# A change to a kernel

A Trainium2 kernel in raw Bass. Each change is traced through the code before it is run; then its result is given, and at the end why.

## The inputs

From the reference program:

~~~python
D_MODEL = 1024
BATCH = 1
SEQ = 256
DEPTH = 1
CHUNK = 64
Q_BLOCK = 128
A_HEADS = 8
A_HEAD_DIM = D_MODEL // 16
A_WIDTH = A_HEADS * A_HEAD_DIM
POOL_WINDOWS = (2, 4, 8, 16)
POOL_GROUPS = len(POOL_WINDOWS)
POOL_WIDTH = D_MODEL // 4
POOL_GROUP_DIM = POOL_WIDTH // POOL_GROUPS
CONV_WIDTH = D_MODEL // 4
CONV_K = 3
N_BRANCH = 3
MIX_WIDTH = A_WIDTH + POOL_WIDTH + CONV_WIDTH
D_FF = 4 * D_MODEL
RMS_EPS = 1e-6
NEG_INF = -1e30
IN_COLS = 3 * A_WIDTH + A_HEADS + POOL_WIDTH + 3 * CONV_WIDTH + N_BRANCH * D_MODEL
MIX_WIDTH_2 = D_MODEL
HEAD_DIM = 64
A_WIDTH_2 = D_MODEL // 4
B_WIDTH = D_MODEL // 2
C_WIDTH = D_MODEL // 4
A_HEADS_2 = A_WIDTH_2 // HEAD_DIM
B_HEADS = B_WIDTH // HEAD_DIM
C_GROUPS = C_WIDTH // HEAD_DIM
IN_COLS_2 = 2 * A_WIDTH_2 + 3 * B_WIDTH + 2 * C_WIDTH
CHUNK_2 = 128
MOBA_BLOCK = 256
MOBA_TOPK = 3
Q_BLK = 64
CONV_WIDTH_2 = 31
MEM_LEN = 256
X_HEADS = 4
X_HEAD_DIM = D_MODEL // X_HEADS
D_FF_2 = 4 * D_MODEL
EPS = 1e-6
def setup_inputs(seed=0):
    out = dict(first_inputs(seed))
    for name, value in second_inputs(seed + 1).items():
        if name != "x":
            out[name + "_2"] = value
    return out
def setup_inputs(seed=0):
    import zlib
    import numpy as np
    out = dict(_drawn_inputs(seed))
    spreads = {}
    factors = {'g_mix_post': 2.904,
     'g_ff_pre': 2.889,
     'g_ff_post': 3.222,
     'b_f': 64.0,
     'pool_scale': 2.904,
     'gate_ln_g_2': 14.076,
     'gate_ln_b_2': 35.165,
     'b_s_2': 25.903,
     'b_dw_2': 3.026,
     'conv_gn_b_2': 20.365,
     'conv_gn_g_2': 4.137,
     'post_ffn_g_2': 2.732}
    for name, (base, spread) in spreads.items():
        noise = np.random.default_rng([zlib.crc32(name.encode()), seed]).standard_normal(out[name].shape)
        drawn = base * np.exp(spread * noise) if base else spread * noise
        out[name] = __import__('jax').numpy.asarray(drawn.astype(out[name].dtype))
    for name, factor in factors.items():
        out[name] = (out[name] * factor).astype(out[name].dtype)
    return out
~~~

## The kernel

This version passes the check below. Parts that the changes do not touch are left out, as marked.

~~~python
from contextlib import ExitStack
import numpy as np
import concourse.bass as bass
import concourse.mybir as mybir
from concourse.alu_op_type import AluOpType as ALU
F32 = mybir.dt.float32
F32R = mybir.dt.float32r
ACT = mybir.ActivationFunctionType
AX = mybir.AxisListType
P = 128
D = 1024
S = 256
NT = S // P
KD = D // P
UK = 2
UN = 512
RING = 4
NEG = -1e30
EPS = 1e-6
NH, DH = 8, 64
# ... lines 21 to 23 left out
FF_STEPS = 8
FF_LEAD, FF_NEXT, FF_BANKS = (0,), (2, 6), (0, 2)
# ... lines 26 to 31 stand in the diff
ROWS = (("b_ada", 2), ("g_mix_post", 0), ("b_ada", 5), ("g_ff_post", 0))
SMALL_LOADS = 5
# ... lines 34 to 92 left out
    for c0 in (2048, 512, 1024):
# ... lines 94 to 102 left out
def ada_source(t, a):
    w = t["w_ada"][0]
    if a < ADA_FIRST:
        rows = w[bass.ds((a % RING) * UK * P, UK * P)]
# ... lines 107 to 110 left out
def as_f32(ap):
    return ap.bitcast(F32)
# ... lines 113 to 116 left out
class Count:
    def __init__(self, sem, base):
        self.sem, self.base = sem, base
    def at(self, n):
        return self.sem, self.base + n
class Shared:
    def __init__(self, new, names):
        self.sems, self.n = {name: new(name) for name in names}, dict.fromkeys(names, 0)
    def stage(self, name, per):
        base = self.n[name]
        self.n[name] += per
        return Count(self.sems[name], base)
# ... lines 129 to 139 left out
    def scaled(self, tt, n=0):
# ... lines 141 to 169 left out
class Signals:
    def __init__(self, new):
# ... lines 172 to 178 left out
        self.fl_in = new("forget_weights_in")
        self.x_in = [new("x_in0"), new("x_in1")]
        self.row_cols_in = new("row_columns_in")
        self.ada_turned, self.ada_part = new("ada_blocks_turned"), new("ada_part_sums")
# ... lines 183 to 193 stand in the diff
        self.xqt, self.ff2t = Turn(turns, False), Turn(turns, False, by_tile=True)
        posts = Shared(new, Post.NAMES)
# ... lines 196 to 201 left out
        self.att1, self.att2, self.cross = Attention(attentions), Attention(attentions), Attention(attentions)
        self.mem_keys_hi, self.mem_keys, self.mem_values = new("mem_keys_hi"), new("mem_keys"), new("mem_values")
        self.value_hi, self.value_lo, self.prob_lo = new("mem_value_hi"), new("mem_value_lo"), new("cross_prob_lo")
        self.x_turned, self.v_part, self.v_sum = new("x_turned_out"), new("v_part"), new("v_sum")
        self.mix_cols_ps, self.mix_cols = new("mix_cols_ps"), new("mix_cols")
# ... lines 207 to 213 stand in the diff
        self.conv_in, self.conv_tap = new("conv_in"), new("conv_tap")
        self.mixers_ps, self.mixers_hi, self.mixers_br = new("mixers_ps"), new("mixers_hi"), new("mixers_br")
# ... lines 216 to 236 left out
class Memory:
    def __init__(self, nc, ctx):
        def sb(name, shape, dt=F32):
            return ctx.enter_context(nc.sbuf_tensor(name, [P] + shape, dt))
# ... lines 241 to 243 left out
        with nc.sbuf_tensor("ada_ring", [P, 2, UK, UN], F32) as ada_raw, nc.sbuf_tensor("ada_acc", [P, 4, UN], F32) as acc:
# ... lines 245 to 248 left out
        with nc.sbuf_tensor("h_f32", [P, KD, S], F32) as h_f32:
# ... lines 250 to 255 left out
        with nc.sbuf_tensor("mem_k", [P, KD, S], F32) as mem_k:
            spare_k = mem_k[:, :, :]
        self.mem_k_hi = sb("mem_k_hi", [KD, S], F32R)
        with nc.sbuf_tensor("mem_v", [P, NT, D], F32) as mem_v:
            self.mem_v = mem_v[:, :, :]
        self.value_lo = sb("mem_v_lo", [NT, D], F32R)
        gates = self.gates = sb("gates", [3 * KD, S])
        with nc.sbuf_tensor("q_T", [P, 4, S], F32) as q_T, nc.sbuf_tensor("k_T", [P, 4, S], F32) as k_T:
# ... lines 264 to 266 left out
        self.v_tok = sb("v_tok", [NT, NH * DH])
        mix = self.mix = sb("mix", [KD, S])
        soft = sb("softmax", [2, 384])
        with nc.sbuf_tensor("prob_T", [P, 2, 512], F32) as prob_T:
            probT = prob_T[:, :, :]
        self.cross_pT_hi = sb("cross_prob_T_hi", [2, 512], F32R)
        self.rows = sb("post_rows", [2, D])
        with nc.sbuf_tensor("ada_blocks_turned", [P, D], F32) as ada_turned:
# ... lines 275 to 277 left out
        self.row_cols = sb("row_columns", [2, 2, BLOCK])
        self.fold = sb("block_fold", [P])
# ... lines 280 to 286 stand in the diff
        self.half = sb("minus_half", [KD])
        self.adacol = sb("ada_cols", [32])
        self.silu_c = sb("silu_c", [KD])
        stat = self.stat = sb("stat", [32])
# ... lines 291 to 304 stand in the diff
        self.banks = ctx.enter_context(nc.psum_tensor("bank", [P, 8, UN], F32))
        self.bank = [self.banks[:, b, :] for b in range(8)]
        def floats(a, b):
            return gates[:, a:b].rearrange("p a s -> p (a s)").rearrange("p (e c) -> p e c", e=2)
        def two_units(buf):
            return buf.rearrange("p a b -> p (a b)").rearrange("p (r k n) -> p r k n", k=UK, n=UN)
        spare = [two_units(spare_k), two_units(self.mem_v[:, :, :])]
        self.ada_raw = [ada_raw[:, 0], ada_raw[:, 1], spare[0][:, 0], spare[0][:, 1], spare[1][:, 0], spare[1][:, 1]]
        self.mem = mix[:, :, :].rearrange("p a s -> p (a s)").rearrange("p (a d) -> p a d", a=NT)
        self.norm = gates[:, 0:8].rearrange("p a s -> p (a s)").rearrange("p (a d) -> p a d", a=NT)
# ... lines 315 to 328 stand in the diff
        self.conv_y2, self.conv_sq = mix[:, 4:6], pair(mix, 6)
        self.u_T, self.vg = mix[:, 0:2], mix[:, 2:4]
        self.ya = gates[:, 18:20]
# ... lines 332 to 334 left out
        self.soft1 = [soft] * 4
# ... lines 336 to 338 left out
        self.cross_prob = [gates[:, a:a + 2] for a in (16, 18, 8, 10)]
# ... lines 340 to 363 left out
    def then(self, ins):
        self.mark(ins)
        self.wait()
def parts():
    return [(e, tt, c0, c1) for e in range(2) for tt, (c0, c1) in enumerate(CUTS)]
def sp_program(nc, t, out, m, s):
    sp = nc.sync
    units = unit_sources(t)
    def load(u):
        if u >= RING:
            sp.wait_ge(s.lo_done, u - (RING - 1))
        tall = MEM_KE <= u < FF1 or MEM_K1 <= u < GELU2
        sp.dma_start(m.tall(m.raw, u) if tall else m.raw[:, m.slot(u)], units[u]).then_inc(s.raw_in[m.slot(u)], DMA)
    def load_ada(a):
        slot = ada_slot(a)
        if ada_before(a) is not None:
            sp.wait_ge(s.ada_used, ada_before(a) + 1)
            if ada_before(a) == ADA_DIRECT[0]:
                sp.wait_ge(s.mix_cols_ps, 1)
        dst = m.ada_raw[slot]
        for i, src in enumerate(ada_source(t, a)):
            sp.dma_start(dst[:, :, i * S:i * S + S] if a < ADA_FIRST else dst.rearrange("p k n -> p (k n)"),
                         src).then_inc(s.ada_in[slot], DMA)
    for tt in range(NT):
        sp.dma_start(m.x[:, tt, :], t["x"][0][tt * P:tt * P + P, :]).then_inc(s.x_in[tt], DMA)
# ... lines 389 to 392 left out
    for q in range(1, RING):
# ... lines 394 to 400 left out
        load(u + 3)
        load_ada(a + 3)
# ... lines 403 to 408 stand in the diff
    for tt in range(NT):
        for n in range(2):
            cs = slice(n * UN, n * UN + UN)
            sp.wait_ge(*s.post_ff2.x.at(2 * tt + n + 1))
            sp.dma_start(out[0][tt * P:tt * P + P, cs], m.x[:, tt, cs]).then_inc(s.out_done, DMA)
    sp.wait_ge(s.out_done, 2 * NT * DMA)
def act_program(nc, t, m, s):
    act = nc.scalar
    own = Own(act, s.act_own)
    bank, cols, stat, mix, gates = m.bank, m.cols, m.stat, m.mix, m.gates
    def hi(u):
        if u >= UNITS:
            return
        act.wait_ge(s.raw_in[m.slot(u)], (u // RING + 1) * DMA)
        if u >= RING:
            act.wait_ge(s.used, u - (RING - 1))
        act.copy(m.hi[:, m.slot(u)], m.raw[:, m.slot(u)]).then_inc(s.hi_done, 1)
    def after(u):
        hi(u + RING)
    def square_sum(turn, tt, src, junk=m.junk):
        act.activation(junk, src[:, tt, :], ACT.Square, accum_out=stat[:, tt:tt + 1]).then_inc(turn.squares.sem, 1)
# ... lines 430 to 434 left out
    def gain_hi(turn, gain, dst, pairs=range(KD // 2), ps=m.chunk_ps, single=None):
        for b in pairs:
            act.wait_ge(*turn.turned.at(b + 1))
            for k in (2 * b, 2 * b + 1):
                if b == single and k % 2:
                    act.wait_ge(*turn.lo.at(k))
                act.activation(dst[:, k, :], ps(k), ACT.Copy, scale=gain[:, k:k + 1]).then_inc(turn.hi.sem, 1)
# ... lines 442 to 448 left out
        for dst, done in ((m.h_hi, turn.hi), (m.h_f32, turn.made)):
            act.activation(dst[:, k, :], src, ACT.Identity, bias=m.adacol[:, k:k + 1],
                           scale=m.adacol[:, 8 + k:9 + k]).then_inc(done.sem, 1)
    def take_half(u_end, b, dst, sem):
        act.wait_ge(s.used, u_end)
        act.copy(dst, bank[b][:, :]).then_inc(sem, 1)
    def take_hi(u_end, b0, dst, sem):
        act.wait_ge(s.used, u_end)
        for i in range(2):
            act.copy(pair(dst, 2 * i), bank[b0 + i][:, :]).then_inc(sem, 1)
    def take_values(u_end, b0, n):
        act.wait_ge(s.used, u_end)
        for i in range(2):
            act.copy(m.mem_v[:, i, n * UN:n * UN + UN], bank[b0 + i][:, :]).then_inc(s.mem_values, 1)
    def load_row(dst, name, sem, c0=0):
        act.dma_start(dst, t[name][0:1, c0:c0 + D].broadcast_to([P, D])).then_inc(sem, DMA)
# ... lines 465 to 471 left out
        for tt in range(NT):
# ... lines 473 to 476 left out
        for e, tt, c0, c1 in parts():
# ... lines 478 to 484 left out
        for e, tt, c0, c1 in parts():
# ... lines 486 to 488 left out
    def take_both(a, g, b, turned):
        act.wait_ge(*a.turned.at(g + 1))
        act.copy(turned, m.banks[:, b:b + 2, 0:384]).then_inc(a.probT.sem, 1)
    def attended_hi(a, g, b, tile, n=1):
        act.wait_ge(*a.out.at(g + 1))
        act.copy(m.br_hi[:, tile:tile + n].rearrange("p a s -> p (a s)"), bank[b][:, 0:n * S]).then_inc(a.br_hi.sem, 1)
    act.dma_start(cols[:, :], t["columns"]).then_inc(s.cols_in, DMA)
    act.wait_ge(s.cols_in, DMA)
    act.activation(m.silu_c[:, :], cols[:, 0:KD], ACT.Silu).then_inc(s.silu_ok, 1)
    for tt in range(NT):
        act.wait_ge(s.x_in[tt], DMA)
        square_sum(s.xm, tt, m.x)
    for tt in range(NT):
        scale_rows(s.xm, tt, m.x, m.norm)
    for b in (1, 2, 3):
        act.wait_ge(*s.xm.turned.at(b + 1))
        act.copy(pair(m.h_f32, 2 * b), bank[4 + b][:, :]).then_inc(s.x_turned, 1)
    hi(0)
    def affine_quarter(q):
        act.wait_ge(s.mix_cols, 2 * q + 2)
        act.wait_ge(s.x_turned, q)
        for k in (UK * q, UK * q + 1):
            affine(s.xm, k, m.h_f32[:, k, :])
# ... lines 512 to 515 left out
    for q in range(RING - 1):
# ... lines 517 to 521 left out
        act.copy(m.v_more[q - 1] if q else m.v_tok[:, 0, :], bank[4 if q else 7][:, :]).then_inc(s.v_part, 1)
        hi(u + 3)
# ... lines 524 to 542 stand in the diff
    act.activation(m.fl_exp, m.fl_exp, ACT.Ln, bias=1.0).then_inc(s.fl_ln, 1)
# ... lines 544 to 549 stand in the diff
        act.wait_ge(s.ada_used, a)
        act.wait_ge(s.mix_cols_ps, RING)
# ... lines 552 to 554 left out
    def attention1(step):
        for g, at in enumerate(ATT1_AT):
            if step == at + 1:
                exponentials(s.att1, g, m.soft1[g])
            if step == at + 2:
                normalize(s.att1, g, m.soft1[g])
            if step == at + 4:
                take_both(s.att1, g, 6, m.turned1[g])
# ... lines 563 to 571 left out
    for c in range(6):
        for j in range(RING):
# ... lines 574 to 595 left out
            if i == 13:
# ... lines 597 to 601 left out
                act.copy(m.br_hi[:, 6:8, :], m.conv_y1).then_inc(s.mixers_hi, 1)
                act.dma_start(m.mem, t["mem_2"][0].rearrange("(a p) d -> p a d", p=P)).then_inc(s.mem_in, DMA)
    def merged_hi(n):
        for i in range(2):
            act.wait_ge(s.merged_turned, 2 * n + i + 1)
            act.copy(two(m.h_hi, 4 * n + 2 * i), m.merged_ps(n, i)).then_inc(s.merged_hi, 1)
    for j in range(2 * RING):
        after(BRANCH + j)
        if j < NT:
            if j == 0:
                act.wait_ge(s.mem_in, DMA)
                act.wait_ge(*s.att1.scores.at(4))
# ... lines 614 to 642 left out
    act.copy(pair(m.mem_k_hi, 4), bank[2][:, :]).then_inc(s.mem_keys_hi, 1)
    load_row(m.rows[:, 0, :], "post_mix_g_2", s.post_mix_row_in)
    def feed_forward(f, post, beside=None):
        def hidden_hi(j, w2_end, tile0):
            if w2_end is not None:
                act.wait_ge(s.used, w2_end)
            for i in range(2):
                act.wait_ge(*f.squared.at(2 * j + i + 1))
                act.copy(pair(m.br_hi, tile0 + 2 * i), pair(m.hid, 2 * i)).then_inc(f.hi.sem, 1)
# ... lines 652 to 710 left out
    for tt in range(NT):
# ... lines 712 to 725 left out
    for u0, dst, sem, b0 in ((Q2, m.qT, s.q2_out, 2), (K2, m.kT, s.k2_out, 0)):
# ... lines 727 to 800 left out
        for tt in range(NT):
# ... lines 802 to 814 left out
        for tt in range(NT):
# ... lines 816 to 878 left out
def dve_program(nc, m, s):
    dve = nc.vector
    own = Own(dve, s.dve_own)
    bank, cols, stat, mix, gates = m.bank, m.cols, m.stat, m.mix, m.gates
# ... lines 883 to 889 left out
    def ada():
# ... lines 891 to 902 left out
        if k == 0:
            dve.wait_ge(s.ada_in[slot], loads * DMA)
# ... lines 905 to 933 left out
    def gain_lo(turn, gain, dst_hi, dst_lo, pairs=range(KD // 2), ps=m.chunk_ps, single=None):
# ... lines 935 to 940 left out
    def shifted(turn, gain, shift, k):
        if k % 2 == 0:
            dve.wait_ge(*turn.hi.at(k + 2))
        dve.tensor_scalar(m.h_f32[:, k, :], m.chunk_ps(k), gain[:, k:k + 1], shift[:, k:k + 1], ALU.mult,
                          ALU.add).then_inc(turn.made.sem, 1)
# ... lines 946 to 952 left out
    def take_half(u_end, b, dst, sem):
        dve.wait_ge(s.used, u_end)
        dve.tensor_copy(dst, bank[b][:, :]).then_inc(sem, 1)
    def take_lo(hi_done, b0, hi, dst, sem, n=0):
        for i in range(2):
            dve.wait_ge(hi_done, n + i + 1)
            dve.tensor_tensor(pair(dst, 2 * i), bank[b0 + i][:, :], as_f32(pair(hi, 2 * i)), ALU.subtract).then_inc(sem, 1)
    def keys_lo(n, k):
        dve.wait_ge(s.mem_keys_hi, n + 1)
        dve.tensor_tensor(pair(m.mem_k_lo, k), bank[2][:, :], as_f32(pair(m.mem_k_hi, k)), ALU.subtract).then_inc(s.mem_keys, 1)
# ... lines 963 to 968 left out
    def ada_sum(n):
        dve.wait_ge(s.ada_turned, n + 1)
        dve.tensor_reduce(m.ada_part[:, n, :], m.ada_turned[:, :].rearrange("p (j c) -> p j c", c=BLOCK), AX.X,
                          ALU.add).then_inc(s.ada_part, 1)
    def folded_columns(b, c0, at, b_at, gain=None):
        for a in range(P // BLOCK):
            rows = slice(a * BLOCK, a * BLOCK + BLOCK)
            src = bank[b][rows, c0:c0 + BLOCK].rearrange("p (k a) -> p k a", a=P // BLOCK)[:, :, a]
# ... lines 977 to 979 left out
        else:
            own.then(ins)
            dst = m.adacol[:, at:at + KD]
            dve.scalar_tensor_tensor(out=dst, in0=dst, scalar=1.0, in1=cols[:, gain:gain + KD], op0=ALU.add,
                                     op1=ALU.mult).then_inc(s.ff_cols, 1)
    def folded_row(b, n, i):
        dve.wait_ge(s.row_folded, i + 1)
        dve.wait_ge(s.row_cols_in, DMA)
        part = m.ada_part[:, n, :]
        dve.tensor_tensor(part, bank[b][:, 0:BLOCK], m.row_cols[:, i, 0, :], ALU.add).then_inc(s.gate_row, 1)
        dve.wait_ge(s.gate_row, 3 * i + 1)
        dve.tensor_tensor(part, part, m.row_cols[:, i, 1, :], ALU.mult).then_inc(s.gate_row, 1)
    def spread_row(n, i):
        dve.wait_ge(s.gate_row, 3 * i + 2)
        dve.transpose(m.rows[:, i, :].rearrange("p (j c) -> p j c", c=BLOCK),
                      m.ada_part[:, n, :].unsqueeze(2).to_broadcast([P, BLOCK, BLOCK])).then_inc(s.gate_row, 1)
    def post_scale(post, n, tt, b, row, factor=None):
# ... lines 997 to 1004 left out
    def post_add(post, tt, width):
        dve.wait_ge(*post.scaled.at(post.nth(1, tt)))
        dve.wait_ge(*post.rstd.at(tt + 1))
        for n in range(D // width):
            cs = slice(n * width, n * width + width)
            dve.scalar_tensor_tensor(out=m.x[:, tt, cs], in0=m.norm[:, tt, cs], scalar=stat[:, 28 + tt:29 + tt],
                                     in1=m.x[:, tt, cs], op0=ALU.mult, op1=ALU.add).then_inc(post.x.sem, 1)
    def take_scores(a, g, b0, b1, soft, forget):
        dve.wait_ge(*a.scores.at(g + 1))
        mx, negmx, _ = m.pair_stats(g)
        for e, tt, c0, c1 in parts():
# ... lines 1016 to 1024 stand in the diff
                                               op0=ALU.mult, op1=ALU.add)
        ins.then_inc(a.logits.sem, 1)
        dve.wait_ge(*a.logits.at(g + 1))
        for e, tt, c0, c1 in parts():
            i = 2 * e + tt
            ins = dve.tensor_reduce(mx[:, i:i + 1], soft[:, e, c0:c1], AX.X, ALU.max)
# ... lines 1031 to 1036 left out
    def attended_lo(a, g, b, tile, n=1):
        dve.wait_ge(*a.br_hi.at(g + 1))
        flat = slice(tile, tile + n)
        dve.tensor_tensor(m.br_lo[:, flat].rearrange("p a s -> p (a s)"), bank[b][:, 0:n * S],
                          as_f32(m.br_hi[:, flat].rearrange("p a s -> p (a s)")), ALU.subtract).then_inc(a.br.sem, 1)
    def split_to_branch(src, tile, n, done):
        ks = slice(tile, tile + n)
        own.then(dve.tensor_copy(m.br_hi[:, ks, :], src))
        dve.tensor_tensor(m.br_lo[:, ks, :], src, as_f32(m.br_hi[:, ks, :]), ALU.subtract).then_inc(done, 1)
    dve.wait_ge(s.cols_in, DMA)
    dve.wait_ge(s.silu_ok, 1)
    def first_columns(chunk, b, done_ps, done):
# ... lines 1049 to 1051 left out
        dve.tensor_tensor(both_rows(m.adacol, 0), bank[b][:, 0:2 * P:P], both_rows(cols, B_ADA), ALU.add).then_inc(done, 1)
        dve.wait_ge(done, 1)
        scale = m.adacol[:, 8 + chunk:9 + chunk]
        dve.scalar_tensor_tensor(out=scale, in0=scale, scalar=1.0, in1=cols[:, G_MIX + chunk:G_MIX + chunk + 1],
                                 op0=ALU.add, op1=ALU.mult).then_inc(done, 1)
    def norm_columns(q, b):
# ... lines 1058 to 1060 left out
        dve.tensor_tensor(quarter(m.adacol, 0), bank[b][:, 0:4].rearrange("p (a b) -> p a b", b=2),
                          quarter(cols, B_ADA), ALU.add).then_inc(s.mix_cols, 1)
        dve.wait_ge(s.mix_cols, 2 * q + 1)
        scale = m.adacol[:, 8 + 2 * q:10 + 2 * q]
        dve.scalar_tensor_tensor(out=scale, in0=scale, scalar=1.0, in1=cols[:, G_MIX + 2 * q:G_MIX + 2 * q + 2],
                                 op0=ALU.add, op1=ALU.mult).then_inc(s.mix_cols, 1)
    def add_values(q):
# ... lines 1068 to 1073 left out
        dve.tensor_tensor(v, v, m.v_more[q - 1] if q < RING - 1 else bank[4][:, :], ALU.add).then_inc(s.v_sum, 1)
# ... lines 1075 to 1078 left out
    dve.tensor_tensor(m.lo[:, 0, 0, :], m.raw[:, 0, 0, :], as_f32(m.hi[:, 0, 0, :]), ALU.subtract).then_inc(s.lo_first, 1)
    first_columns(1, 0, s.mix_cols_ps, s.mix_cols)
    dve.tensor_tensor(m.lo[:, 0, 1, :], m.raw[:, 0, 1, :], as_f32(m.hi[:, 0, 1, :]), ALU.subtract).then_inc(s.lo_done, 1)
# ... lines 1082 to 1086 left out
    for q in range(RING - 1):
# ... lines 1088 to 1098 left out
            if q < RING - 2:
                ada()
# ... lines 1101 to 1114 stand in the diff
    dve.tensor_copy(m.v_tok[:, 1, :], bank[5][:, :]).then_inc(s.v_sum, 1)
    after(11)
    after(12)
# ... lines 1118 to 1124 stand in the diff
    dve.wait_ge(s.fl_sum, 2)
    dve.tensor_tensor(m.fl_z, m.fl_z, bank[4][rows, 0:S], ALU.add).then_inc(s.fl_sum, 1)
    dve.wait_ge(s.fl_sum, 3)
# ... lines 1128 to 1131 left out
    take_half(16, 7, pair(mix, 2), s.mixA_out)
    dve.wait_ge(s.fl_ln, 1)
# ... lines 1134 to 1143 stand in the diff
            dve.wait_ge(s.cum_ps, 1)
# ... lines 1145 to 1153 stand in the diff
    def attended1(step):
        for g, at in enumerate(ATT1_AT):
            if step == at + 5:
                attended_lo(s.att1, g, 6, g)
# ... lines 1158 to 1190 left out
    for n in range(2):
        for br, (units, banks) in enumerate(zip(((0, 1), (2,), (3,)), BRANCH_BANKS[n])):
            for j in units:
                u = BRANCH + RING * n + j
                if j == units[-1]:
# ... lines 1196 to 1201 left out
                    for i in range(2 if br else 0):
# ... lines 1203 to 1206 left out
                        dve.tensor_tensor(acc, acc, pair(gates, KD * br + 4 * n + 2 * i),
                                          ALU.add).then_inc(s.merged_sum if br == 2 else s.merged_two, 1)
# ... lines 1209 to 1251 left out
    dve.wait_ge(s.small_in, SMALL_LOADS * DMA)
    for tile in range(2):
        row = m.bs_row[:, tile, :]
        ins = dve.scalar_tensor_tensor(out=row, in0=bank[3][:, tile * P:tile * P + P],
                                       scalar=cols[:, C_LNB + tile:C_LNB + tile + 1], in1=row, op0=ALU.mult, op1=ALU.add)
# ... lines 1257 to 1338 left out
    for tt in range(NT):
# ... lines 1340 to 1376 left out
        for tt in range(NT):
# ... lines 1378 to 1460 left out
    for tt in range(NT):
# ... lines 1462 to 1471 left out
        for tt in range(NT):
# ... lines 1473 to 1480 left out
        for tt in range(NT):
# ... lines 1482 to 1524 left out
    dve.wait_ge(s.post_x_row_in, DMA)
# ... lines 1526 to 1528 left out
    def tile_low(tt, chunks):
        dve.wait_ge(s.tile_hi, KD * tt + chunks[-1] + 1)
        tok = slice(tt * P, tt * P + P)
        for k in chunks:
            dve.scalar_tensor_tensor(out=m.h_lo[:, k, tok], in0=m.tile_ps(tt, k), scalar=cols[:, G_FF2 + k:G_FF2 + k + 1],
                                     in1=as_f32(m.h_hi[:, k, tok]), op0=ALU.mult, op1=ALU.subtract).then_inc(s.tile_lo, 1)
    for tt in range(NT):
# ... lines 1536 to 1548 left out
    dve.wait_ge(s.post_ff_row_in, DMA)
    feed_forward(s.ff2, s.post_ff2, m.rows[:, 0, :], UN)
def pool_program(nc, t, m, s):
    pool = nc.gpsimd
    own = Own(pool, s.pool_own)
    stat, mix, gates, cols = m.stat, m.mix, m.gates, m.cols
    def then_sem(ins, sem, n):
        ins.then_inc(sem, 1)
        pool.wait_ge(sem, n)
# ... lines 1558 to 1562 left out
        ins = rstd(stat[:, tt:tt + 1], stat[:, 2 + tt:3 + tt], stat[:, 4 + tt:5 + tt], D)
# ... lines 1564 to 1566 left out
        for tt in range(NT):
# ... lines 1568 to 1572 left out
    def post_half(post, tt, c=1.0 / D):
# ... lines 1574 to 1576 left out
    def post_rstd(post, tt, c=1.0 / D):
        pool.wait_ge(*post.squares.at(post.nth(1, tt)))
        dst = stat[:, 28 + tt:29 + tt]
        own.then(pool.tensor_scalar(stat[:, 26 + tt:27 + tt], stat[:, 21 + 2 * tt:22 + 2 * tt], c,
                                    stat[:, 24 + tt:25 + tt], ALU.mult, ALU.add))
        ins = pool.tensor_tensor(dst, stat[:, 26 + tt:27 + tt], m.half[:, 0:1], ALU.pow)
# ... lines 1583 to 1585 left out
        for tt in range(NT):
            post_half(post, tt)
        for tt in range(NT):
            post_rstd(post, tt)
    own.then(pool.memset(m.ident[:, :], 0.0))
    then_sem(pool.affine_select(out=m.ident[:, :], in_=m.ident[:, :], compare_op=ALU.not_equal, fill=1.0, base=0,
                                pattern=[[-1, P]], channel_multiplier=1), s.ident_ok, 1)
    own.then(pool.memset(m.half[:, :], -0.5))
    then_sem(pool.memset(m.ones[:, :], 1.0), s.ones_ok, 1)
# ... lines 1595 to 1609 stand in the diff
    for a in (2, 3):
# ... lines 1611 to 1618 stand in the diff
    own.then(pool.memset(m.wpool[:, :, :], 0.0))
    own.then(pool.iota(m.cnt16[:, 2, :], pattern=[[1, 16]], base=1, channel_multiplier=0,
                       allow_small_or_imprecise_dtypes=True))
    for g, w in enumerate(WINDOWS):
# ... lines 1623 to 1625 left out
    then_sem(pool.memset(m.pad_u[:, :, :], 0.0), s.consts_ok, 1)
    pool.wait_ge(s.used, 3 * RING - 1)
# ... lines 1628 to 1635 stand in the diff
        c = 64 * (g % 2)
        pool.dma_start(m.wpool[c:c + 64, g // 2, c:c + 64], t["w_pool"][0][g]).then_inc(s.wpool_in, DMA)
    pool.wait_ge(s.fl_ps, 1)
    load_small(m.ws_T[:, :, :], t["w_s_T"])
# ... lines 1640 to 1645 stand in the diff
    for tile in range(2):
        own.then(pool.memset(m.win_a[:, 0:padw], 0.0))
        own.then(pool.memset(m.win_b[:, 0:padw], 0.0))
        own.then(pool.tensor_copy(m.pad_u[:, tile, padw:padw + S], mix[:, tile, :]))
        src = m.pad_u[:, tile, 0:padw + S]
        bufs = (m.win_a, m.win_b)
        for step in range(2 * tile + 2):
            shift = 2 ** step
            rows = slice(64, P) if step == 2 * tile + 1 else slice(0, P)
            dst = bufs[step % 2]
            own.then(pool.tensor_tensor(dst[rows, shift:padw + S], src[rows, shift:padw + S],
                                        src[rows, 0:padw + S - shift], ALU.add))
            if step == 2 * tile:
                low = dst
            src = dst
        for rows, buf in ((slice(0, 64), low), (slice(64, P), src)):
            own.then(pool.tensor_tensor(m.pooled[rows, tile, :], buf[rows, padw:padw + S], m.rcount[rows, tile, :],
                                        ALU.mult))
            ins = pool.tensor_tensor(m.pooled[rows, tile, :], m.pooled[rows, tile, :], mix[rows, tile, :], ALU.subtract)
            if tile == 1 and buf is src:
# ... lines 1666 to 1671 stand in the diff
             s.conv_in, 1)
    y = m.conv_y1
    for k in range(1, TAPS3):
        pool.wait_ge(s.conv_tap, k + 1)
        own.then(pool.tensor_tensor(y, y, m.conv_taps[k], ALU.add))
    then_sem(pool.tensor_tensor(y, y, mix[:, 4:6, :], ALU.mult), s.conv_ok, 1)
    norm_rows(s.mem)
    for tt in range(NT):
        post_half(s.post1, tt)
    for tt in range(NT):
        post_rstd(s.post1, tt)
        norm_tile(s.ff1t, tt)
    then_sem(pool.memset(m.pad_u[:, :, 0:TAPS31 - 1], 0.0), s.pad_zero, 1)
# ... lines 1685 to 1688 left out
    then_sem(rstd(var, m.gate_stat[:, 4:6], m.gate_stat[:, 6:8], 1), s.gate_rstd, 1)
    pool.wait_ge(s.conv_var, 1)
    then_sem(rstd(stat[:, 8:16], stat[:, 8:16], stat[:, 16:24], 1), s.conv_rstd, 1)
    post_rstds(s.post2)
    norm_both(s.xqt)
    then_sem(pool.tensor_scalar(m.r_logit, m.r_token, 1.0 / 16, 1.0, ALU.mult, ALU.mult), s.r_logit, 1)
    for tt in range(NT):
# ... lines 1696 to 1698 left out
    then_sem(pool.tensor_tensor(m.r2, m.r_token, m.r_token, ALU.mult), s.r2_ok, 1)
    own.then(pool.tensor_tensor(m.r4, m.r2, m.r2, ALU.mult))
    own.then(pool.tensor_scalar(m.r4, m.r4, 1.0 / D, 1.0, ALU.mult, ALU.mult))
    for tt in range(NT):
        post_half(s.post_ff2, tt, m.r4[:, tt:tt + 1])
        post_rstd(s.post_ff2, tt, m.r4[:, tt:tt + 1])
def pe_program(nc, m, s):
    pe = nc.tensor
    bank, mix = m.bank, m.mix
# ... lines 1708 to 1716 left out
    def lead_features(u, k0, x_hi, x_lo, banks, first, last, turn):
        pe.wait_ge(s.lo_done, u + 1)
        slot = m.slot(u)
        for k in range(UK):
            pe.wait_ge(*turn.hi.at(k0 + k + 1))
            for f in range(4):
                fc = slice(f * P, f * P + P)
                out = bank[banks[f // 2]][:, (f % 2) * S:(f % 2) * S + S]
                pe.matmul(out, m.hi[:, slot, k, fc], x_hi[:, k0 + k, :], start=first and k == 0 and f % 2 == 0, stop=False,
                          skip_group_check=True)
# ... lines 1727 to 1734 left out
    def lead_tokens(u, k0, x_hi, x_lo, outs, first, last, turn, claims):
        pe.wait_ge(s.hi_done, u + 1)
        slot = m.slot(u)
        for k in range(UK):
            pe.wait_ge(*turn.hi.at(k0 + k + 1))
            for tt in reversed(range(NT)):
# ... lines 1741 to 1743 left out
                pe.matmul(outs[tt], x_hi[:, k0 + k, tok], m.hi[:, slot, k, :], start=first[tt] and k == 0, stop=False,
                          skip_group_check=True)
            pe.wait_ge(*((s.lo_first, 1) if u == k == 0 else (s.lo_done, u + 1)))
            for tt in reversed(range(NT)):
                tok = slice(tt * P, tt * P + P)
                pe.matmul(outs[tt], x_hi[:, k0 + k, tok], m.lo[:, slot, k, :], start=False, stop=False,
                          skip_group_check=True)
# ... lines 1751 to 1772 left out
    def unit_features(u, k0, x_hi, x_lo, banks, first, last, tiles=4, beside=None):
# ... lines 1774 to 1827 left out
    def transposes(turn, src, tt, chunks, ps=m.chunk_ps):
# ... lines 1829 to 1832 left out
    def turn_normed(turn, ahead=None):
        claim(4, 5, 6, 7)
        for tt in range(NT):
# ... lines 1836 to 1843 left out
        for tt in range(NT):
# ... lines 1845 to 1857 left out
    def memory_slab(u, n, b0, after=None, beside=None):
# ... lines 1859 to 1872 left out
    pe.wait_ge(s.ident_ok, 1)
    pe.wait_ge(s.ones_ok, 1)
    pe.wait_ge(s.x_in[0], DMA)
# ... lines 1876 to 1890 left out
                norm_columns(q, 4)
        return beside
# ... lines 1893 to 1899 stand in the diff
        mm.then_inc(s.fl_ps, 1)
        free[4] = s.fl_sum, 3
    def cumulative():
        claim(6)
        pe.wait_ge(s.cum_rows, 1)
        for tt in range(NT):
            ins = pe.transpose(bank[6][:, tt * NH:tt * NH + NH], m.cum_rows[0:NH, tt * P:tt * P + P], m.ident[0:NH, 0:NH])
        ins.then_inc(s.cum_ps, 1)
        free[6] = s.cum_out, 1
    def first_sums(b, chunk, w, rhs, first, last):
        for i in range(2):
            c = (2 * i + chunk) * P
            mm = pe.matmul(bank[b][:, i * P:i * P + P], w[:, c:c + P], rhs, start=first and i == 0, stop=last,
                           skip_group_check=True)
# ... lines 1914 to 1916 left out
    pe.wait_ge(s.silu_ok, 1)
    pe.wait_ge(s.ada_in[a], 2 * DMA)
# ... lines 1919 to 1942 left out
                free[0] = free[1] = s.q_out, 2
# ... lines 1944 to 1966 stand in the diff
        for e in range(2):
            for c in range(0, 3 * P, P):
                ins = pe.transpose(bank[banks[e]][:, c:c + P], soft[:, e, c:c + P], m.ident[:, :])
        ins.then_inc(a.turned.sem, 1)
        free[banks[0]] = free[banks[1]] = a.probT.at(g + 1)
    def attend(a, g, b, turned):
        claim(b)
        pe.wait_ge(*a.probT.at(g + 1))
        for e in range(2):
            vc = slice((2 * g + e) * DH, (2 * g + e) * DH + DH)
# ... lines 1977 to 1983 left out
    def beside1(step):
        here = ATT1_AT.index(step) if step in ATT1_AT else None
        turn = ATT1_AT.index(step - 5) if step - 5 in ATT1_AT else None
        turned = ATT1_AT.index(step - 6) if step - 6 in ATT1_AT else None
        if here is None and turn is None and turned is None:
            return None
        def beside(i):
            if turned is not None and i == (1 if turned == 2 else 0):
                if turned == 0:
                    pe.wait_ge(s.v_sum, 4)
# ... lines 1994 to 2011 stand in the diff
            claim(FOLD_BANK)
            pe.wait_ge(s.consts_ok, 1)
# ... lines 2014 to 2029 left out
    for c in range(6):
        b0 = 2 * ((c + 1) % 2)
        claim(b0, b0 + 1)
        for j in range(RING):
# ... lines 2034 to 2037 left out
            if i == 13:
                claim(7)
                pe.wait_ge(s.pooled, 1)
                pe.wait_ge(s.wpool_in, 4 * DMA)
# ... lines 2042 to 2059 left out
    for n in range(2):
        for br, (units, banks) in enumerate(zip(((0, 1), (2,), (3,)), BRANCH_BANKS[n])):
            claim(*banks)
            if n == 0 and br == 0:
                pe.wait_ge(*s.att1.br.at(4))
# ... lines 2065 to 2090 left out
    for tt in range(NT):
# ... lines 2092 to 2099 left out
    for n, tt in BY_HALF:
# ... lines 2101 to 2107 left out
    def first_slab_by_tile(u0, turn):
        def product(tt, k, x, w, start=False, stop=False):
            return pe.matmul(bank[tt][:, :], x[:, k, tt * P:tt * P + P], w[:, m.slot(u0 + k // UK), k % UK, :], start=start,
                             stop=stop, skip_group_check=True)
        def rounded(tt, chunks, w):
            pe.wait_ge(s.hi_done if w is m.hi else s.lo_done, u0 + chunks[0] // UK + 1)
# ... lines 2114 to 2199 left out
        for n, tt in BY_HALF:
# ... lines 2201 to 2257 left out
    def gate_mix():
# ... lines 2259 to 2261 left out
        for h in range(4):
            for tt in range(NT):
                c0 = (h // 2) * S + tt * P
# ... lines 2265 to 2353 left out
    def cross_scores(h):
# ... lines 2355 to 2358 left out
        for tt in range(NT):
# ... lines 2360 to 2364 left out
        mm.then_inc(s.cross.scores.sem, 1)
        free[b] = s.cross.exp.at(h + 1)
    def cross_turn(h):
        claim(6)
        pe.wait_ge(*s.cross.prob.at(h + 1))
        for kt in range(NT):
            for tt in range(NT):
                c0 = kt * S + tt * P
# ... lines 2373 to 2420 left out
    def turn_tile(tt, n):
        pe.wait_ge(*s.post_x.x.at(2 * tt + n + 1))
        for k in range(4 * n, 4 * n + 4):
            ins = pe.transpose(m.tile_ps(tt, k), m.x[:, tt, k * P:k * P + P], m.ident[:, :])
        ins.then_inc(s.tile_turned, 1)
    for tt in range(NT):
        for i, (n, k) in list(enumerate(XO_ORDER))[XO_AHEAD:]:
# ... lines 2428 to 2435 left out
                mm.then_inc(s.post_x.ahead.sem, 1)
    for n, tt in BY_HALF:
# ... lines 2438 to 2443 stand in the diff
        sp_program(nc, t, out, m, s)
        act_program(nc, t, m, s)
# ... lines 2446 to 2448 left out
_INS = ["x", "c", "w_ada", "b_ada", "g_mix_pre", "g_mix_post", "g_ff_pre", "g_ff_post", "w_in", "b_f", "w_pool",
# ... lines 2450 to 2475 left out
~~~

## The check

Each version is built for the chip and then run in the instruction-level simulator with its race detector on. The run must end, and the outputs must be finite and agree with the reference within bounds. A version can fail by a data race, a semaphore race, a deadlock, NaN or inf, wrong values, a read of memory that it has not written, or a refusal by the build. The simulator fills memory that was never written with NaN and refuses most reads of bytes that still belong to an earlier tile.

## Change 1, to the kernel above

~~~diff
--- before.py
+++ after.py
@@ -26,6 +26,7 @@
 CUTS = ((0, P), (P, P + S))
 DMA = 16
 FL_LO = 32
+KEYS_AFTER = 22
 BLOCK = 32
 FOLD_BANK = 7
 GATE_M, FF_SHIFT, FF_SCALE, GATE_F = range(4)
@@ -183,11 +184,11 @@
         self.post_mix_row_in, self.post_x_row_in, self.post_ff_row_in = (
             new("post_mix_row_in"), new("post_x_row_in"), new("post_ff_row_in"))
         self.out_done = new("out_done")
-        self.ident_ok, self.mask_ok, self.dist_ok, self.consts_ok, self.wsT_ok, self.pad_zero = (
-            new("ident_ok"), new("mask_ok"), new("dist_ok"), new("consts_ok"), new("wsT_ok"), new("pad_zero"))
+        self.ident_ok, self.dist_ok, self.consts_ok, self.wsT_ok, self.pad_zero = (
+            new("ident_ok"), new("dist_ok"), new("consts_ok"), new("wsT_ok"), new("pad_zero"))
         self.lo_first, self.first_cols_ps, self.first_cols = new("lo_first"), new("first_cols_ps"), new("first_cols")
         self.ones_ok = new("ones_ok")
-        self.silu_ok, self.pick_ok, self.rcount_ok = new("silu_ok"), new("pick_ok"), new("rcount_ok")
+        self.silu_ok, self.rcount_ok = new("silu_ok"), new("rcount_ok")
         turns = Shared(new, Turn.NAMES)
         self.xm, self.mem = Turn(turns, True, made=KD), Turn(turns, True)
         self.ff1t, self.in2t = Turn(turns, True, halves=(1, 2), made=KD), Turn(turns, True)
@@ -207,7 +208,8 @@
         self.q_out, self.k_out = new("q_out"), new("k_out")
         self.fl_split, self.fl_ps, self.fl_sum, self.fl_neg, self.fl_ln, self.cum_rows = (
             new("w_fl_split"), new("fl_ps"), new("fl_sum"), new("fl_neg"), new("fl_ln"), new("cum_rows"))
-        self.cum_ps, self.cum_out, self.key_sums = new("cum_ps"), new("cum_out"), new("cum_by_keys")
+        self.cum_ps, self.cum_out = new("cum_ps"), new("cum_out")
+        self.keys_out, self.keys_in, self.keys_masked = new("key_sums_out"), new("key_sums_in"), new("key_sums_masked")
         self.row_folded, self.gate_row = new("row_folded"), new("gate_rows_made")
         self.mixA_out, self.mixB_out = new("mixA_out"), new("mixB_out")
         self.pooled, self.conv_ok = new("pooled"), new("conv_ok")
@@ -280,7 +282,6 @@
         self.pad_u = sb("pad_u", [2, 30 + S])
         self.ident = sb("ident", [P])
         self.ones = sb("ones", [P])
-        self.mask = sb("mask", [S])
         self.dist = sb("neg_dist", [S])
         self.blockmean = sb("block_mean", [P])
         self.cols = sb("vector_columns", [N_COLS])
@@ -291,14 +292,11 @@
         att = self.att = sb("softmax_stats", [48])
         self.stats6 = sb("bn_stats", [2, 6])
         self.w_fl = sb("w_fl", [KD, NH])
-        self.key_sums = sb("cum_by_keys", [S], F32R)
-        self.low_rows = sb("minus_one_in_low_rows", [1])
-        self.pick = sb("head_picker", [NH], F32R)
         self.cum8 = sb("cum_log_f_8", [NT, NH])
         self.bf_col = sb("b_f_column", [1])
         self.rcount = sb("pool_rcount", [2, S])
         self.wpool = sb("w_pool_blocks", [2, P])
-        with nc.sbuf_tensor("w_fl_parts", [P, KD, FL_LO + 2 * NH], F32R) as fl_parts:
+        with nc.sbuf_tensor("w_fl_parts", [P, KD, FL_LO + NH], F32R) as fl_parts:
             self.fl_parts = fl_parts[:, :, :]
         self.ws_T = sb("w_s_T", [4, P])
         self.bs_row = sb("b_s_rows", [2, P])
@@ -315,14 +313,14 @@
         self.junk = gates[:, 20:24].rearrange("p a s -> p (a s)")
         self.win_a = gates[:, 12:14].rearrange("p a s -> p (a s)")
         self.win_b = gates[:, 14:16].rearrange("p a s -> p (a s)")
-        rows = slice(0, 2 * NH)
+        rows = slice(0, NH)
         self.fl_exp, self.fl_z, self.fl_part, self.fl_relu = (gates[rows, a, :] for a in (16, 21, 22, 23))
         self.cum_plain, self.cum_rows = self.fl_part, self.fl_z
-        self.key_round = gates[:, 17, :].bitcast(F32R)
         self.pooled = gates[:, 18:20]
         self.conv_y1 = gates[:, 16:18]
         self.conv_taps = [gates[:, 16:18], gates[:, 12:14], gates[:, 14:16]]
         self.cnt16 = att[:, :].rearrange("p (a w) -> p a w", w=16)
+        self.key_sums = self.rows[:, 1, :].rearrange("p (h c) -> p h c", c=P), self.h_f32
         self.r_token = stat[:, 4:6]
         self.v_more = [pair(gates, 8), pair(gates, 10)]
         self.hid = self.h_f32[:, 0:4]
@@ -403,6 +401,9 @@
         load(u + 4)
     for u in range(ADA_FIRST - RING + 1, UNITS):
         load(u)
+        if u == KEYS_AFTER:
+            sp.wait_ge(s.keys_out, DMA)
+            sp.dma_start(m.key_sums[1], t["key_sums"].unsqueeze(0).broadcast_to([P, NH, S])).then_inc(s.keys_in, DMA)
         for a in range(ADA_FIRST, ADA_UNITS):
             if ada_at(a) == u + 1:
                 load_ada(a)
@@ -524,19 +525,16 @@
         hi(u + 4)
         affine_quarter(q + 1)
         hi(u + 5)
-    fl_twice = m.w_fl[:, :, :].unsqueeze(2).to_broadcast([P, KD, 2, NH])
-    def fl_pairs(c):
-        return m.fl_parts[:, :, c:c + 2 * NH].rearrange("p k (a h) -> p k a h", a=2)
     act.wait_ge(s.consts_ok, 1)
-    act.wait_ge(s.fl_in, 3 * DMA)
-    act.copy(fl_pairs(0), fl_twice).then_inc(s.fl_split, 1)
+    act.wait_ge(s.fl_in, 2 * DMA)
+    act.copy(m.fl_parts[:, :, 0:NH], m.w_fl[:, :, :]).then_inc(s.fl_split, 1)
     for u in range(10, 13):
         after(u)
     take_half(14, 0, pair(m.qT, 0), s.q_out)
     after(13)
     take_half(15, 2, pair(m.kT, 0), s.k_out)
     act.wait_ge(s.fl_ps, 1)
-    act.copy(m.fl_part, bank[4][FL_LO:FL_LO + 2 * NH, 0:S]).then_inc(s.fl_sum, 1)
+    act.copy(m.fl_part, bank[4][FL_LO:FL_LO + NH, 0:S]).then_inc(s.fl_sum, 1)
     after(14)
     act.wait_ge(s.fl_neg, 1)
     own.then(act.activation(m.fl_exp, m.fl_exp, ACT.Exp))
@@ -544,6 +542,8 @@
     take_half(16, 6, pair(mix, 0), s.mixA_out)
     act.dma_start(m.row_cols[:, :, :, :], t["row_columns"]).then_inc(s.row_cols_in, DMA)
     after(15)
+    act.wait_ge(s.cum_rows, 1)
+    act.dma_start(t["key_sums"], m.cum_rows).then_inc(s.keys_out, DMA)
     def ada_begin():
         a = ADA_FIRST
         act.wait_ge(s.ada_in[ada_slot(a)], ada_loads(a) * DMA)
@@ -1016,9 +1016,9 @@
             src = bank[b1 if e else b0][:, c0:c1]
             keys = slice(P, S) if tt == 0 else slice(0, S)
             if forget:
-                ins = dve.scalar_tensor_tensor(out=soft[:, e, c0:c1], in0=src,
-                                               scalar=m.cum8[:, tt, 2 * g + e:2 * g + e + 1], in1=m.mask[:, keys],
-                                               op0=ALU.add, op1=ALU.add)
+                head = 2 * g + e
+                ins = dve.scalar_tensor_tensor(out=soft[:, e, c0:c1], in0=src, scalar=m.cum8[:, tt, head:head + 1],
+                                               in1=m.key_sums[tt][:, head, :], op0=ALU.add, op1=ALU.add)
             else:
                 slope = 2.0 ** (-8.0 * (2 * g + e + 1) / NH)
                 ins = dve.scalar_tensor_tensor(out=soft[:, e, c0:c1], in0=m.dist[:, keys], scalar=8.0 * slope, in1=src,
@@ -1101,14 +1101,10 @@
         lo(u + 5)
     dve.wait_ge(s.consts_ok, 1)
     dve.wait_ge(s.ident_ok, 1)
-    dve.tensor_tensor(m.pick[0:2 * NH, :], m.ident[0:2 * NH, 0:NH], m.ident[0:2 * NH, NH:2 * NH],
-                      ALU.add).then_inc(s.pick_ok, 1)
     dve.reciprocal(m.rcount[:, :, 0:16], m.cnt16[:, 0:2, :]).then_inc(s.rcount_ok, 1)
     after(10)
     dve.wait_ge(s.fl_split, 1)
-    dve.tensor_tensor(m.fl_parts[:, :, FL_LO:FL_LO + 2 * NH].rearrange("p k (a h) -> p k a h", a=2),
-                      m.w_fl[:, :, :].unsqueeze(2).to_broadcast([P, KD, 2, NH]),
-                      as_f32(m.fl_parts[:, :, 0:2 * NH]).rearrange("p k (a h) -> p k a h", a=2),
+    dve.tensor_tensor(m.fl_parts[:, :, FL_LO:FL_LO + NH], m.w_fl[:, :, :], as_f32(m.fl_parts[:, :, 0:NH]),
                       ALU.subtract).then_inc(s.fl_split, 1)
     for q in (1, 2, 3):
         add_values(q)
@@ -1118,7 +1114,7 @@
     take_half(14, 1, pair(m.qT, 2), s.q_out)
     after(13)
     take_half(15, 3, pair(m.kT, 2), s.k_out)
-    rows = slice(0, 2 * NH)
+    rows = slice(0, NH)
     dve.wait_ge(s.fl_sum, 1)
     dve.scalar_tensor_tensor(out=m.fl_z, in0=bank[4][rows, S:2 * S], scalar=m.bf_col[rows, :], in1=m.fl_part, op0=ALU.add,
                              op1=ALU.add).then_inc(s.fl_sum, 1)
@@ -1134,10 +1130,6 @@
     dve.wait_ge(s.fl_neg, 2)
     own.then(dve.tensor_tensor_scan(m.cum_plain, m.fl_relu, m.fl_exp, 0.0, ALU.add, ALU.add))
     dve.tensor_scalar(m.cum_rows, m.cum_plain, 8.0, None, ALU.mult).then_inc(s.cum_rows, 1)
-    dve.wait_ge(s.cum_rows, 1)
-    own.then(dve.tensor_copy(m.key_round[rows, :], m.cum_rows))
-    dve.scalar_tensor_tensor(out=m.key_sums[rows, :], in0=as_f32(m.key_round[rows, :]), scalar=m.low_rows[rows, :],
-                             in1=m.cum_rows, op0=ALU.mult, op1=ALU.add).then_inc(s.key_sums, 1)
     after(15)
     def attention1(step):
         if step == 1:
@@ -1145,9 +1137,9 @@
             dve.tensor_scalar(m.cum8[:, :, :].rearrange("p a h -> p (a h)"), bank[6][:, 0:2 * NH], -1.0, None,
                               ALU.mult).then_inc(s.cum_out, 1)
             dve.wait_ge(s.cum_out, 1)
-            dve.wait_ge(s.mask_ok, 1)
         for g, at in enumerate(ATT1_AT):
             if step == at:
+                dve.wait_ge(s.keys_masked, 2)
                 take_scores(s.att1, g, 4, 5, m.soft1[g], True)
             if step == at + 2:
                 reciprocals(s.att1, g)
@@ -1595,15 +1587,10 @@
     norm_rows(s.xm)
     def load_small(dst, src):
         pool.dma_start(dst, src).then_inc(s.small_in, DMA)
-    own.then(pool.memset(m.mask[:, :], 0.0))
-    then_sem(pool.affine_select(out=m.mask[:, :], in_=m.mask[:, :], compare_op=ALU.is_ge, fill=8 * NEG, base=P,
-                                pattern=[[-1, S]], channel_multiplier=1), s.mask_ok, 1)
     own.then(pool.iota(m.dist[:, :], pattern=[[1, S]], base=-P, channel_multiplier=-1,
                        allow_small_or_imprecise_dtypes=True))
     then_sem(pool.affine_select(out=m.dist[:, :], in_=m.dist[:, :], compare_op=ALU.is_ge, fill=NEG, base=P,
                                 pattern=[[-1, S]], channel_multiplier=1), s.dist_ok, 1)
-    own.then(pool.memset(as_f32(m.pick[:, :]), 0.0))
-    own.then(pool.memset(as_f32(m.key_sums[:, :]), 0.0))
     own.then(pool.memset(as_f32(m.fl_parts), 0.0))
     block = m.fold[:, 0:BLOCK]
     own.then(pool.tensor_tensor(block, m.ident[:, 0:BLOCK], m.ident[:, BLOCK:2 * BLOCK], ALU.add))
@@ -1611,8 +1598,6 @@
         own.then(pool.tensor_tensor(block, block, m.ident[:, a * BLOCK:a * BLOCK + BLOCK], ALU.add))
     for a in (1, 2, 3):
         own.then(pool.tensor_copy(m.fold[:, a * BLOCK:a * BLOCK + BLOCK], block))
-    own.then(pool.memset(m.low_rows[:, :], -1.0))
-    own.then(pool.memset(m.low_rows[0:NH, :], 0.0))
     own.then(pool.memset(m.blockmean[:, :], 0.0))
     own.then(pool.memset(m.blockmean[0:64, 0:64], 1.0 / 64))
     own.then(pool.memset(m.blockmean[64:128, 64:128], 1.0 / 64))
@@ -1628,8 +1613,7 @@
     fl_at = 3 * NH * DH
     pool.dma_start(m.w_fl[:, :, :], t["w_in"][0][:, fl_at:fl_at + NH].rearrange("(k p) n -> p k n",
                                                                                 p=P)).then_inc(s.fl_in, DMA)
-    for i in range(2):
-        pool.dma_start(m.bf_col[i * NH:i * NH + NH, :], t["b_f"][0:1, :].rearrange("o h -> h o")).then_inc(s.fl_in, DMA)
+    pool.dma_start(m.bf_col[0:NH, :], t["b_f"][0:1, :].rearrange("o h -> h o")).then_inc(s.fl_in, DMA)
     for h in range(4):
         load_small(m.bs_row[64 * (h % 2):64 * (h % 2) + 64, h // 2, :], t["b_s_2"][0][h:h + 1, :].broadcast_to([64, P]))
     for g in range(4):
@@ -1640,6 +1624,11 @@
     pool.wait_ge(s.small_in, SMALL_LOADS * DMA)
     then_sem(pool.affine_select(out=m.ws_T[:, :, :], in_=m.ws_T[:, :, :], compare_op=ALU.is_ge, fill=0.0, base=0,
                                 pattern=[[0, 4], [1, P]], channel_multiplier=-1), s.wsT_ok, 1)
+    def mask_keys():
+        pool.wait_ge(s.keys_in, DMA)
+        for i, dst in enumerate((m.key_sums[0], m.key_sums[1][:, :, P:S])):
+            then_sem(pool.affine_select(out=dst, in_=m.key_sums[1][:, :, i * P:i * P + P], compare_op=ALU.is_ge, fill=8 * NEG,
+                                        base=0, pattern=[[0, NH], [-1, P]], channel_multiplier=1), s.keys_masked, i + 1)
     pool.wait_ge(s.mixA_out, 2)
     pool.wait_ge(s.rcount_ok, 1)
     padw = 16
@@ -1666,6 +1655,8 @@
                 then_sem(ins, s.pooled, 1)
             else:
                 own.then(ins)
+            if tile == 0 and buf is low:
+                mask_keys()
     pool.wait_ge(s.mixB_out, 2)
     own.then(pool.memset(m.pad_u[:, :, 0:TAPS3 - 1], 0.0))
     then_sem(pool.tensor_tensor(m.pad_u[:, :, TAPS3 - 1:TAPS3 - 1 + S], mix[:, 6:8, :], mix[:, 2:4, :], ALU.mult),
@@ -1893,7 +1884,7 @@
     def forget_logits():
         claim(4)
         pe.wait_ge(s.fl_split, 2)
-        rows = slice(0, FL_LO + 2 * NH)
+        rows = slice(0, FL_LO + NH)
         for k in range(KD):
             mm = pe.matmul(bank[4][rows, :], m.fl_parts[:, k, :], m.h_both[:, k].rearrange("p a s -> p (a s)"),
                            start=k == 0, stop=k == KD - 1)
@@ -1944,23 +1935,13 @@
     free[5] = s.v_sum, 4
     free[2] = free[3] = s.k_out, 2
     free[6] = free[7] = s.mixA_out, 2
-    def scores(a, g, banks, forget=False):
+    def scores(a, g, banks):
         for e, tt, c0, c1 in parts():
             rows = slice(64 * e, 64 * e + 64)
             mm = pe.matmul(bank[banks[e]][:, c0:c1], m.qT[rows, g, tt * P:tt * P + P], m.kT[rows, g, 0:c1 - c0],
-                           start=tt == 0, stop=not forget, skip_group_check=True)
-        if not forget:
-            scored(a, g, banks, mm)
-    def scored(a, g, banks, mm):
+                           start=tt == 0, stop=True, skip_group_check=True)
         mm.then_inc(a.scores.sem, 1)
         free[banks[0]] = free[banks[1]] = a.logits.at(g + 1)
-    def add_sums(a, g, banks, i):
-        e, tt, c0, c1 = parts()[i]
-        head = 2 * g + e
-        mm = pe.matmul(bank[banks[e]][:, c0:c1], m.pick[:, head:head + 1].to_broadcast([P, P]),
-                       m.key_sums[:, 0:c1 - c0], start=False, stop=True, skip_group_check=True)
-        if i == 3:
-            scored(a, g, banks, mm)
     def turn_prob(a, g, banks, soft):
         claim(*banks)
         pe.wait_ge(*a.prob.at(g + 1))
@@ -1994,18 +1975,12 @@
                 attend(s.att1, turned, 6, m.turned1[turned])
             if i == 1 and turn is not None:
                 turn_prob(s.att1, turn, (6, 7), m.soft1[turn])
-            if here is None:
-                return
-            if i == 0:
+            if here is not None and i == (0 if turn is None else 1):
                 claim(4, 5)
                 if here == 0:
                     pe.wait_ge(s.q_out, 2)
                     pe.wait_ge(s.k_out, 2)
-                    pe.wait_ge(s.key_sums, 1)
-                    pe.wait_ge(s.pick_ok, 1)
-                scores(s.att1, here, (4, 5), True)
-            if i < 4:
-                add_sums(s.att1, here, (4, 5), i)
+                scores(s.att1, here, (4, 5))
         return beside
     def fold_gate(i):
         if i == 0:
@@ -2438,6 +2413,7 @@
         free[2 * n + tt] = s.post_x.scaled.at(s.post_x.nth(n, tt))
     feed_forward(s.ff2, s.ff2t, s.post_ff2, turn=turn_tile)
 def build(nc, t, out):
+    t["key_sums"] = nc.dram_tensor("key_sums_out", (NH, S), F32, kind="Internal").ap()
     with ExitStack() as ctx:
         s = Signals(lambda name: ctx.enter_context(nc.semaphore(name)))
         m = Memory(nc, ctx)
~~~

### Trace

1. The hunks in the diff's order:
 - `KEYS_AFTER = 22` is new.
 - Semaphores `mask_ok`, `pick_ok` and `key_sums` go; `keys_out`, `keys_in` and `keys_masked` come.
 - SBUF tensors `mask`, `key_sums` (F32R), `low_rows` and `pick` go, and `fl_parts` narrows from 48 to 40 columns.
 - Forget rows shrink from 16 partitions to 8, `key_round` goes, and `m.key_sums` becomes a pair of views: `rows[:, 1]` as [P, 8, 128] and `h_f32` [P, 8, 256].
 - SP, after load 22, reads DRAM `key_sums` broadcast into `h_f32`.
 - ACT splits 8 columns, waits `fl_in` at 2*DMA, copies bank 4 partitions 32 to 39, and stores `cum_rows` to DRAM after `after(15)`.
 - DVE loses `pick`, `key_round` and `key_sums`; `take_scores` adds `m.key_sums[tt]`; a `keys_masked` wait is added.
 - Pool loses the mask and pick setup and one bias load, and gains `mask_keys`.
 - PE loses `add_sums`, scores close with `stop=True`, and the slot in `beside` moves.
 - `build` makes an internal DRAM tensor.

2. Forget projection. Pool clears all of `fl_parts`. ACT writes columns 0:8 and DVE writes 32:40, so 8:32 stays zero. The stationary operand has 40 columns and `rows = slice(0, FL_LO + NH)` is 40 output partitions, so they agree. ACT reads `bank[4][FL_LO:FL_LO + NH, 0:S]`, which is partitions 32:40, into 8 rows; DVE reads partitions 0:8 of both halves. All are [8, 256] and start at a quadrant boundary. The group still starts at k=0 and stops at k=7.

3. `fl_in` now counts one `w_fl` load and one `bf_col` load, 32 in all. ACT waits `2 * DMA`, exactly that full total, so neither load can be partial. `bf_col[0:8]` is written and `bf_col[rows, :]` reads 0:8. Does the narrower temporary move `ws_T` onto live bytes? `fl_parts` falls from 1536 to 1280 bytes per partition and `ws_T` takes 2048. If it reuses that space, its load still follows `pool.wait_ge(s.fl_ps, 1)`, after the matmuls that read `fl_parts`. SBUF use falls.

4. DRAM round trip. DVE writes `m.cum_rows` with `.then_inc(s.cum_rows, 1)`. ACT waits `s.cum_rows, 1`, then issues the store, which adds 16 to `keys_out` on completion. SP waits `s.keys_out, DMA` before the broadcast read. The Trainium skill's DMA page says queue placement does not order a dependent DMA and the full completion count does. This is the full count of a semaphore with one DMA, so both the DRAM write before read and the semaphore are ordered. Shapes are (8, 256) on the store and [128, 8, 256] on the load, from a step-0 broadcast source; the destination names each element once with partitions in dim 0.

5. Can the source row be overwritten during the store? `cum_rows` is `gates[0:8, 21]`. The next writers of that tile are the later gate results or `junk`, on ACT or DVE. DVE reaches attention only past `keys_masked`, which follows `keys_in` and so `keys_out`. ACT's exponentials need DVE's logits. A writer before the first attention step would have to stand in lines left out; none is printed.

6. Does the broadcast overwrite a live `h_f32`? It holds the normalized input. ACT writes it in `affine`, and its split feeds the projection matmuls. The forget matmuls read every `h_both[:, k]`, and `fl_ps`, then `cum_rows`, follow them. ACT issues the store after waiting on DVE's `cum_rows`, and SP waits on that store, so writes and reads of the old `h_f32` come first. Later printed uses, `shifted` and `hid`, belong to the feed-forward stages after attention 1. The allocation lines beside `h_f32` are left out, so an alias there cannot be read.

7. `rows[:, 1]` is 1024 floats, 8 by 128. Its printed other writer in this stage is `spread_row(n, 1)`, the feed-forward gate row, on DVE. Is that before the last `take_scores`? The call is in lines left out; both accesses are on DVE, but its position cannot be settled. `GATE_F` is index 3, the last of the four sections, which suggests a late call. No printed line shows an earlier fill.

8. Mask. For i=0, `dst` is `key_sums[0]`, read from `h_f32[:, :, 0:128]`, keeping where p - j >= 0: queries 0:128 over keys 0:128. For i=1 it is in place on columns 128:256, again p - j >= 0: queries 128:256 over keys 128:256. Columns 0:128 remain unmasked for the second query tile, which is right. The i=0 source is not altered by i=1. Patterns `[[0, NH], [-1, P]]` match [8, 128]. Both operands are SBUF, legal for GpSimd.

9. `take_scores`: tt=0 uses c0:c1 = 0:128 and `key_sums[0][:, head, :]`, 128 wide. tt=1 uses 128:384 and `h_f32[:, head, :]`, 256 wide. Heads run from 0 (g=0, e=0) to 7 (g=3, e=1). The instruction has one PSUM input and one SBUF tensor. The value is score minus 8 times the query sum plus 8 times the key sum, with fill -8e30. This is the old sum, now without splitting the key sums into F32R parts.

10. `keys_masked`: only Pool increments it, 1 then 2, each after completion, and it waits between them. DVE waits for 2 before each group, so both views are finished. `cum_out` still guards `cum8`.

11. Deadlock? At u=22, `load` waits `lo_done` 19, units 0 to 18. DVE's `after(14)` and `after(15)` follow its lead of four units, so unit 18 is split before the attention steps. The store needs only `cum_rows`, issued before DVE's `after(15)`, and ACT's `after(15)`, which needs raw unit 19, loaded before SP blocks. Loads 20 to 22 are already issued. Pool waits `mixA_out` 2, `rcount_ok` and `small_in`, all from earlier work. It then stops in tile 0 for `keys_in`; `pooled` is wanted by PE only at i=13, beyond the loads needed here. Interposed ada loads depend on left-out tables; nothing printed closes a cycle.

12. PE. `scores` zeroes each bank by `start` at tt=0. tt=1 writes other columns, 128:384, whose written-bits were cleared, so it overwrites. `stop=True` now ends each part. The increment goes on the last matmul, which completes in order. `claim(4, 5)` follows the forget bank's release `fl_sum` 3. With `turn`, `scores` follows `turn_prob` at i=1 on disjoint banks 6 and 7. The prior code finished scoring at i=3, so DVE is served no later. The dropped `key_sums` and `pick_ok` waits guarded only removed operands.

13. Names: does the DRAM tensor `key_sums_out` clash with the semaphore of that name? The passing kernel already has `ada_blocks_turned` as both semaphore and SBUF tensor, so the two kinds keep separate names. `self.rows` and `self.h_f32` exist before the tuple is made. No printed line still names `m.mask`, `m.pick`, `low_rows` or `key_round`.

14. No fault follows from the printed lines. The riskiest access is the broadcast into `h_f32`, closed by `sp.wait_ge(s.keys_out, DMA)` behind `cum_rows`; its consumer is closed by `dve.wait_ge(s.keys_masked, 2)`. What remains open is the position of `spread_row(n, 1)`, hidden aliases, and the ada load waits. The forecast is a pass.

Verdict before the run: it passes the check (chance of passing: 77 in 100).

### Result

The version passed the check. It also gave the right result on a Trainium2 chip.

## Why change 1 passed

A near version failed with a data race:

~~~text
RaceCondition: Single-core race (core 0)
WRITE(softmax) without proper synchronization with prior op READ(softmax) which is PE instruction #572, but this WRITE is only synchronized with PE instructions through #568.
Prior Instruction I-4571 :  PE Matmult wait:S[prob]>=1 out=[dt.float32@bank_set+3072:[[4096, 128], [1, 128]]] in=[dt.float32@ident_set:[[128, 128], [1, 128]], dt.float32@softmax_set:[[768, 128], [1, 128]]] start_tensor_calc=True stop_tensor_calc=True is_transpose=True tile_size=(128, 128) tile_position=(0, 0) 
[cut]
~~~

From that version to this one:

~~~diff
--- before.py
+++ after.py
@@ -1976,7 +1976,5 @@
             if i == 1 and turn is not None:
                 turn_prob(s.att1, turn, (6, 7), m.soft1[turn])
-            if here is None:
-                return
-            if i == 0:
+            if here is not None and i == (0 if turn is None else 1):
                 claim(4, 5)
                 if here == 0:
~~~

The change drops `add_sums`, so the scores of a group no longer occupy the four `beside` slots, and the place of `scores` relative to `turn_prob` decides whether the softmax buffer is safe. All four groups share one buffer: `self.soft1 = [soft] * 4`. DVE's `take_scores` for the next group overwrites it, while PE's `turn_prob` for an earlier group still reads it through six transposes.

In `take_scores` the printed guard at entry is `dve.wait_ge(*a.scores.at(g + 1))`. That wait covers the buffer only if the matmul that increments `scores` comes after the transposes in PE's order. The line `if here is not None and i == (0 if turn is None else 1):` puts `scores` at i=1, after `turn_prob`, whenever a step does both. The PSUM page of the Trainium skill states that matmuls start and complete in program order, so the score count then implies that the transposes have read the buffer.

The near version issued `scores` at i=0, before `turn_prob` at i=1. Its message shows this: a WRITE to `softmax` ordered with PE only through #568, while the reading transpose, `is_transpose=True` on `softmax_set`, is #572. The writer's instruction is cut; it is likely the `scalar_tensor_tensor` of `take_scores`. Before the change the increment came at i=3, after `turn_prob`.

The trace in hindsight. The forecast was right, but the deciding place was passed over. Step 12 saw that with `turn` the scores follow `turn_prob` at i=1, yet justified it by "disjoint banks 6 and 7" and never tested the shared softmax buffer. Step 14 named the `h_f32` broadcast as the riskiest access; the near version's race was on `softmax`.

Step 12's "`claim(4, 5)` follows the forget bank's release `fl_sum` 3" is true of bank 4 but is not the full account: `free[5]` was set to `s.v_sum, 4`. Step 12 is false in "zeroes each bank by `start`": `start` clears the written-bits of the bank and leaves the data, and the overwrite that the step goes on to state follows from the cleared bits.

The pass settles for the simulator the doubts of steps 5, 6, 7 and 11 about overwriting, aliases and a cycle; the chip run gave the right result.

To carry over. When a change moves the matmul whose semaphore admits a writer to a shared buffer, check that every earlier PE read of that buffer still precedes that matmul in issue order, besides checking the PSUM banks.
